# A change to a kernel

A Trainium2 kernel in raw Bass for eight cores. Each change is traced through the code before it is run; then its result is given, and at the end why.

## The inputs

From the reference program:

~~~python
D_MODEL = 1024
BATCH = 16
SEQ = 4096
DEPTH = 1
GRID_W = 64
CTX_LEN = 256
POOL_WIDTH = 512
POOL_WINDOWS = (2, 4, 8, 16)
POOL_GROUPS = len(POOL_WINDOWS)
POOL_GC = POOL_WIDTH // POOL_GROUPS
N_HEADS = 16
N_KV_HEADS = 4
GROUP = N_HEADS // N_KV_HEADS
HEAD_DIM = 64
ATTN_WIDTH = N_HEADS * HEAD_DIM
KV_WIDTH = N_KV_HEADS * HEAD_DIM
WINDOW = 128
Q_BLOCK = 128
ROPE_BASE = 10000.0
ROPE_AXIS_DIM = HEAD_DIM // 2
EPS = 1e-6
NEG_INF = -1e30
SPLITS = (POOL_WIDTH, POOL_WIDTH, ATTN_WIDTH, KV_WIDTH, KV_WIDTH, ATTN_WIDTH, 2 * D_MODEL)
IN_WIDTH = POOL_WIDTH * 2 + ATTN_WIDTH * 2 + KV_WIDTH * 2 + 2 * D_MODEL
K_OFF = 2 * POOL_WIDTH + ATTN_WIDTH
V_OFF = K_OFF + KV_WIDTH
kernel_name = "hybrid_pool_window_gqa_dit_block"
def setup_inputs(seed: int = 0) -> dict:
    key = jax.random.key(seed)
    ks = jax.random.split(key, 16)
    f32 = jnp.float32
    nrm = lambda k, shp, s: jax.random.normal(k, shp, f32) * s
    return {
        "x": nrm(ks[0], (BATCH, SEQ, D_MODEL), 1.0),
        "c": nrm(ks[1], (BATCH, D_MODEL), 1.0),
        "ctx": nrm(ks[2], (BATCH, CTX_LEN, D_MODEL), 1.0),
        "c_ctx": nrm(ks[3], (D_MODEL,), 1.0),
        "w_mod": nrm(ks[4], (DEPTH, D_MODEL, 3 * D_MODEL), 0.5 * D_MODEL ** -0.5),
        "b_mod": nrm(ks[5], (DEPTH, 3 * D_MODEL), 0.02),
        "norm_pre_g": 1.0 + nrm(ks[6], (DEPTH, D_MODEL), 0.05),
        "norm_post_g": 1.0 + nrm(ks[7], (DEPTH, D_MODEL), 0.05),
        "w_in": nrm(ks[8], (DEPTH, D_MODEL, IN_WIDTH), D_MODEL ** -0.5),
        "pool_w": nrm(ks[9], (DEPTH, POOL_GROUPS, POOL_GC, POOL_GC), POOL_GC ** -0.5),
        "pool_scale": 0.5 + nrm(ks[10], (DEPTH, POOL_WIDTH), 0.1),
        "sink": nrm(ks[11], (DEPTH, N_HEADS), 0.5),
        "w_branch_a": nrm(ks[12], (DEPTH, POOL_WIDTH, D_MODEL), POOL_WIDTH ** -0.5),
        "w_branch_b": nrm(ks[13], (DEPTH, ATTN_WIDTH, D_MODEL), ATTN_WIDTH ** -0.5),
        "w_out": nrm(ks[14], (DEPTH, D_MODEL, D_MODEL), D_MODEL ** -0.5),
    }
~~~

## The kernel

This version passes the check below. Parts that the changes do not touch are left out, as marked.

~~~python
import numpy as np
from contextlib import ExitStack
import concourse.bass as bass
import concourse.mybir as mybir
from concourse.ap import AP
from concourse.bass_utils import run_bass_kernel_spmd
F32 = mybir.dt.float32
BF16 = mybir.dt.bfloat16
AF = mybir.ActivationFunctionType
ALU = mybir.AluOpType
D = 1024
NCORES = 8
BPC = 2
CTX = 256
EPS = 1e-6
BIG = 3.0e38
NWB = 11
POOL_WINDOWS = (2, 4, 8, 16)
ENGINES = ("pe", "act", "dve", "pool", "sp")
class Buf:
    __slots__ = ("name", "last_w", "readers", "excl", "touch")
    def __init__(self, name, excl=False):
        self.name = name
        self.last_w = None
        self.readers = []
        self.touch = 0
        self.excl = excl
class Tracker:
    def __init__(self):
        self.ops = {e: [] for e in ENGINES}
        self.count = {}
        self.known = {e: {} for e in ENGINES}
        self.snap = {}
        self.opn = 0
    def _need(self, eng, ev, waits):
# ... lines 36 to 42 left out
        if val > self.count.get(key, 0):
            raise RuntimeError(f"pending event {ev} needed by {eng}")
        waits[key] = max(waits.get(key, 0), val)
    def _apply_waits(self, eng, waits):
        kn = self.known[eng]
        for key, val in waits.items():
# ... lines 49 to 51 left out
            if sn:
                for k2, v2 in sn.items():
                    if kn.get(k2, 0) < v2:
                        kn[k2] = v2
    def emit(self, eng, fn, reads=(), writes=(), inc=True, dma_sem=None):
        waits = {}
        self.opn += 1
# ... lines 59 to 87 left out
        for b in writes:
            b.last_w = ev
            b.readers = []
        self.ops[eng].append((sorted(waits.items()), fn, incspec))
        return ev
    def barrier(self):
        allv = dict(self.count)
        for eng in ENGINES:
# ... lines 96 to 102 left out
            if waits:
                self.ops[eng].append((sorted(waits.items()), None, None))
    def final_wait(self, eng, keys):
        waits = {k: self.count[k] for k in keys if self.count.get(k, 0) > 0}
        self._apply_waits(eng, waits)
        self.ops[eng].append((sorted(waits.items()), None, None))
    def replay_engine(self, eng, eobj, sems):
        for waits, fn, incspec in self.ops[eng]:
            for key, val in waits:
                eobj.wait_ge(sems[key], val)
            if fn is None:
                continue
            ins = fn(eobj)
            if incspec is not None:
                ins.then_inc(sems[incspec[0]], incspec[1])
def rope_tables(L):
    nt = L // 128
    t = np.arange(L)
    freqs = (10000.0 ** (-np.arange(16, dtype=np.float64) / 16.0)).astype(np.float32)
    out = np.zeros((128, 2, L), np.float64)
    for a, pos in enumerate((t // 64, t % 64)):
        ang = (freqs[:, None] * pos.astype(np.float32)[None, :]).astype(np.float32).astype(np.float64)
        for g in range(4):
            out[32 * g + 16 * a:32 * g + 16 * a + 16, 0] = np.cos(ang)
            out[32 * g + 16 * a:32 * g + 16 * a + 16, 1] = np.sin(ang)
    return np.ascontiguousarray(out.reshape(128, 2, nt, 128).transpose(2, 0, 1, 3).reshape(nt, 128, 256).astype(np.float32))
def edge_tables():
    out = np.ones((2, 4, 8), np.float64)
    for g, w in enumerate(POOL_WINDOWS):
        h = w // 2
        for c in range(8):
            if c < h:
                out[0, g, c] = w / (c + h)
            back = 8 - c
            if back < h:
                out[1, g, c] = w / (back + h)
    return np.ascontiguousarray(np.broadcast_to(out.reshape(1, 64), (128, 64)).astype(np.float32))
def mask_tables():
    kk = np.arange(128)[:, None]
    qq = np.arange(128)[None, :]
    m = np.zeros((128, 2, 128), np.float32)
    m[:, 0, :] = np.where(qq <= kk, BIG, 0.0)
    m[:, 1, :] = np.where(kk <= qq, BIG, 0.0)
    return m.reshape(128, 256)
def build_program(L, STOP=0):
    NT = L // 128
    nc = bass.Bass("TRN2", target_bir_lowering=False, dynamic_dma_scratch_size=2048)
    def din(name, shape):
        return nc.dram_tensor(name, list(shape), F32, kind="ExternalInput").ap()
    x_d = din("x", [BPC, L, D])
    ctx_d = din("ctx", [BPC, CTX, D])
    cT_d = din("cT", [128, 32])
    win_d = din("w_in", [NWB, 128, 4096])
    wa_d = din("w_a", [128, 4096])
    wb_d = din("w_b", [128, 8192])
    wout_d = din("w_o", [128, 8192])
    poolw_d = din("pool_w", [128, 512])
    wmod_d = din("w_mod", [6, 128, 4096])
    bmodT_d = din("b_modT", [128, 24])
# ... lines 162 to 165 left out
    sink_d = din("sink", [1, 16])
    rope_d = din("rope", [NT, 128, 256])
    wxa_d = din("w_xaT", [128, 4096])
    edge_d = din("edge", [128, 64])
    mask_d = din("mask", [128, 256])
    y_d = nc.dram_tensor("y", [BPC, L, D], F32, kind="ExternalOutput").ap()
    ggs_d = nc.dram_tensor("gg_scr", [BPC, D], F32, kind="ExternalOutput").ap()
    tr = Tracker()
    E = tr.emit
    es = ExitStack()
    semkeys = list(ENGINES)
    def pstep(t):
        return t[:].ap[0][0]
    def view(t, off, dims):
        a = t[:]
        return AP(a.tensor, a.offset + off, [[a.ap[0][0], 128]] + [list(d) for d in dims])
    def pview(t, p0, pn, off, dims):
        a = t[p0:p0 + pn]
        return AP(a.tensor, a.offset + off, [[a.ap[0][0], pn]] + [list(d) for d in dims])
    with es:
        def view2(t):
            a = t[:].bitcast(BF16)
            return AP(a.tensor, a.offset, [list(a.ap[0]), [1024, 8], [1, 1024]])
        def sb(name, shape, dt, stack=es):
            return stack.enter_context(nc.sbuf_tensor("s_" + name, list(shape), dt))
        W = sb("W", [128, NWB, 8, 512], BF16)
        Wa = sb("Wa", [128, 4, D], BF16)
        wmf = [sb(f"wmf{i}", [128, 8, 512], F32) for i in range(2)]
        Wb, Wo = [view2(t) for t in wmf]
        ident = sb("ident", [128, 128], BF16)
        ident4 = sb("ident4", [4, 4], F32)
        edge = sb("edge", [128, 2, 4, 8], F32)
        maskb = sb("maskb", [128, 2, 128], BF16)
        mh = sb("mh", [128, 1], F32)
        gs = sb("gs", [128, 32], F32)
        sh = sb("sh", [128, 32], F32)
        gg = sb("gg", [128, D], F32)
        esink = sb("esink", [128, 16], F32)
        NR = 4
        NH = 4
        NS = 4
        kTc = [sb(f"kTc{i}", [128, 2, CTX], BF16) for i in range(2)]
        vc = [sb(f"vc{i}", [128, 2, 4, 66], BF16) for i in range(2)]
        xs_ = [sb(f"xt{i}", [128, D], F32) for i in range(2)]
        xr = sb("xr", [128, D], F32)
        ropet = sb("ropet", [128, 2, 128], F32)
        xsb = sb("xsb", [128, D], BF16)
        hT = [sb(f"hT{i}", [128, 8, 128], BF16) for i in range(NH)]
        qT = [sb(f"qT{i}", [128, 2, 4, 128], BF16) for i in range(2)]
        scr = [sb(f"scr{i}", [128, 512], F32) for i in range(NS)]
        ub = sb("ub", [128, 512], F32)
        kT = [sb(f"kT{i}", [128, 2, 128], BF16) for i in range(NR)]
        Vr = [sb(f"Vr{i}", [128, 4, 66], BF16) for i in range(NR)]
        XW = NR * 128 + 16
        xp = sb("xp", [128, 4, XW], BF16)
        sA = sb("sA", [128, 4, 142], F32)
        sB = sb("sB", [128, 3, 140], F32)
        ttmp = sb("ttmp", [128, 512], BF16)
        Gb = sb("Gb", [128, D], BF16)
        Ga = sb("Ga", [128, 512], BF16)
        Tm = [sb(f"Tm{i}", [128, 512], BF16) for i in range(2)]
        PT = sb("PT", [128, 5, 4, 512], BF16)
        ya = sb("ya", [128, 512], BF16)
        yb = sb("yb", [128, D], BF16)
        hTc = AP(yb[:].tensor, yb[:].offset, [list(yb[:].ap[0]), [128, 8], [1, 128]])
        ybT = sb("ybT", [128, 8, 128], BF16)
        mg = sb("mg", [128, D], BF16)
        mgT = sb("mgT", [128, 8, 128], BF16)
        small = sb("small", [128, 48], F32)
        NPB = 8
        pbank = [es.enter_context(nc.psum_tensor(f"pb{i}", [128, 512], F32)) for i in range(NPB)]
        pbuf = [Buf(f"pb{i}", excl=True) for i in range(NPB)]
        def _lru(bufs):
            i = min(range(len(bufs)), key=lambda j: bufs[j].touch)
            tr.opn += 1
            bufs[i].touch = tr.opn
            return i
        def next_bank():
            i = _lru(pbuf)
            return pbank[i], pbuf[i]
        B = {}
        def bf(name):
            if name not in B:
                B[name] = Buf(name)
            return B[name]
        dma_sems = []
        def dsem(name):
            if name not in dma_sems:
                dma_sems.append(name)
            return name
        E("pool", lambda e: e.memset(mh[:], -0.5), writes=[bf("mh")])
        def ld(dst_ap, src_ap, bname):
            s_ = dsem("d_" + bname)
            E("sp", lambda e: e.dma_start(out=dst_ap, in_=src_ap), writes=[bf(bname)], dma_sem=s_)
        tmp_off = [0]
        def early(n):
            a = tmp_off[0]
            tmp_off[0] += n
            return xr[:, a:a + n]
# ... lines 265 to 270 left out
        EARLY = [bf(n) for n in ("sinkb", "cT", "sc", "mT", "bmodT", "gpreT", "grow0")]
        def make_ident(t, n, nm):
            E("pool", lambda e: e.memset(t[:], 0.0), writes=[bf(nm)])
            E("pool", lambda e: e.affine_select(out=t[:], in_=t[:], pattern=[[-1, n]], compare_op=ALU.not_equal,
                                                fill=1.0, base=0, channel_multiplier=1),
              reads=[bf(nm)], writes=[bf(nm)])
        make_ident(ident4, 4, "ident4")
        make_ident(ident, 128, "ident")
        def f32_blocks(t, off):
            a = t[:].bitcast(F32)
            return AP(a.tensor, a.offset + off, [list(a.ap[0]), [1, 4096]])
        def f32_at(t, off, k, n):
            a = t[:].bitcast(F32)
            return AP(a.tensor, a.offset + off + k * 512, [list(a.ap[0]), [1, n]])
        wm_home = {0: (wmf[0], None), 1: (wmf[1], None), 2: (W, 7), 3: (W, 9), 4: (wmf[0], None), 5: (wmf[1], None)}
        def wm_bufs(blk):
            return [bf(f"wmf{blk % 2}")] if wm_home[blk][1] is None else [bf(f"W{wm_home[blk][1] + i}") for i in range(2)]
        def wm_rhs(blk, k):
            t, b0 = wm_home[blk]
            return t[:, k, :] if b0 is None else f32_at(t, b0 * 2048, k, 512)
        def load_wmod(blk, q):
            t, b0 = wm_home[blk]
            dst = view(t, 0, [[1, 4096]]) if b0 is None else f32_blocks(t, b0 * 2048)
            E(q, lambda e: e.dma_start(out=dst, in_=wmod_d[blk]), writes=wm_bufs(blk), dma_sem=dsem(f"d_wm{blk}"))
        def load_cast(dst, src, bname, reads=(), also=()):
            E("pool", lambda e: e.dma_start(out=dst, in_=src), reads=reads, writes=[bf(bname)] + list(also), dma_sem=dsem("d_c" + bname))
        def load_w(blk, reads=()):
            load_cast(view(W, blk * 4096, [[1, 4096]]), win_d[blk], f"W{blk}", reads=reads)
        def flat2(t):
            a = t[:].bitcast(BF16)
            return AP(a.tensor, a.offset, [list(a.ap[0]), [1, 8192]])
        def mod_mm(blk):
            pg, pgb = next_bank()
            for k in range(8):
                E("pe", lambda e, k=k: e.matmul(out=pg[0:4, :], lhsT=sc[:, k * 4:(k + 1) * 4], rhs=wm_rhs(blk, k),
                                                start=(k == 0), stop=(k == 7)),
                  reads=wm_bufs(blk) + [bf("sc")], writes=[pgb], inc=(k == 7))
            return pg, pgb
        def mod_row(blk, pg, pgb):
            mr, mrb = scr[blk % 2][0:4, :], bf(f"scr{blk % 2}")
            E("dve", lambda e: e.tensor_copy(out=mr, in_=pg[0:4, :]), reads=[pgb], writes=[mrb])
# ... lines 312 to 339 left out
        def mod_end():
            E("dve", lambda e: e.tensor_copy(out=sh[:], in_=mT[:, 0:32]), reads=[bf("mT")], writes=[bf("sh")])
            E("dve", lambda e: e.scalar_tensor_tensor(out=view(gs, 0, [[4, 8], [1, 4]]), in0=view(mT, 32, [[4, 8], [1, 4]]), scalar=1.0,
                                                      in1=view(gpreT, 0, [[1, 8], [0, 4]]), op0=ALU.add, op1=ALU.mult),
              reads=[bf("mT"), bf("gpreT")], writes=[bf("gs")])
            E("dve", lambda e: e.tensor_scalar_mul(out=gs[:], in0=gs[:], scalar1=32.0), reads=[bf("gs")], writes=[bf("gs")])
        def weights_a():
            load_w(0, reads=[bf("W7")])
            load_cast(view(PT, 0, [[1, 4096]]), wxa_d, "wxaT")
            load_w(2)
            load_w(3)
        def weights_b():
            load_wmod(4, "pool")
            load_wmod(5, "pool")
            load_w(4)
            load_w(5)
            load_w(6)
            load_cast(view(maskb, 0, [[1, 256]]), mask_d, "maskb")
        def weights_c():
            load_w(7)
            load_cast(view(Wa, 0, [[1, 4096]]), wa_d, "Wa", also=[bf("st2"), bf("st3")])
            load_w(8)
        def weights_d():
            load_cast(flat2(wmf[0]), wb_d, "wmf0")
            load_w(9)
            load_w(10)
            load_cast(flat2(wmf[1]), wout_d, "wmf1")
        def load_gg(b):
            E("sp", lambda e: e.dma_start(out=gg[:], in_=ggs_d[b:b + 1, :].partition_broadcast(128)),
              reads=[bf("ggs0"), bf("ggs1")], writes=[bf("gg")], dma_sem=dsem("d_gg"))
        TT = BPC * NT
# ... lines 371 to 373 left out
        def next_scr():
            j = scr_n[0] % NS
            scr_n[0] += 1
            return scr[j], bf(f"scr{j}")
        def make_wp():
            for g in range(4):
                E("dve", lambda e, g=g: e.scalar_tensor_tensor(out=mg[:, g * 128:(g + 1) * 128], in0=scr[3][:, g * 128:(g + 1) * 128],
                                                               scalar=-1.0 / POOL_WINDOWS[g], in1=scr[2][:, g * 128:(g + 1) * 128],
                                                               op0=ALU.mult, op1=ALU.mult),
                  reads=[bf("scr2"), bf("scr3")], writes=[bf("Wp")])
        def fold_pool():
            for k in range(8):
                pb, pbb = next_bank()
                for g in range(4):
                    E("pe", lambda e, k=k, g=g, pb=pb: e.matmul(out=pb[:, g * 128:(g + 1) * 128], lhsT=view(PT, g * 1024 + k * 128, [[1, 128]]),
                                                                rhs=mg[:, g * 128:(g + 1) * 128], start=True, stop=True),
                      reads=[bf("wxaT"), bf("Wp")], writes=[pbb], inc=(g == 3))
                if k % 2 == 0:
                    E("act", lambda e, k=k, pb=pb: e.activation(out=W[:, 1, k, :], in_=pb[:, :], func=AF.Copy), reads=[pbb], writes=[bf("W1")])
                else:
                    E("dve", lambda e, k=k, pb=pb: e.tensor_copy(out=W[:, 1, k, :], in_=pb[:, :]), reads=[pbb], writes=[bf("W1b")])
        for j in range(NR):
            E("pool", lambda e, j=j: e.memset(Vr[j][:, :, 64:66], 1.0), writes=[bf(f"Vr{j}")])
        for j in range(BPC):
            E("pool", lambda e, j=j: e.memset(vc[j % 2][:, :, :, 64:66], 1.0), writes=[bf(f"vc{j % 2}_0"), bf(f"vc{j % 2}_1")])
        loads_n = [0]
        norms_n = [0]
        def load_item(kind, j):
            slot = loads_n[0] % 2
            loads_n[0] += 1
            src = ctx_d[j // 2, (j % 2) * 128:(j % 2 + 1) * 128, :] if kind == "ctx" else x_d[j // NT, (j % NT) * 128:(j % NT + 1) * 128, :]
            E("sp", lambda e: e.dma_start(out=xs_[slot][:], in_=src), writes=[bf(f"xt{slot}")], dma_sem=dsem(f"d_x{slot}"))
        def load_rope(t):
            E("sp", lambda e: e.dma_start(out=view(ropet, 0, [[1, 256]]), in_=rope_d[t % NT]), writes=[bf("ropet")], dma_sem=dsem("d_rope"))
        def norm_src():
            slot = norms_n[0] % 2
            return xs_[slot][:], bf(f"xt{slot}")
        def norm_sq(src=None):
            xt, xb = src or norm_src()
            E("act", lambda e: e.activation(out=xsb[:], in_=xt, func=AF.Square, accum_out=small[:, 0:1]),
              reads=[xb], writes=[bf("xsb"), bf("ss")])
        def norm_rs():
            E("dve", lambda e: e.tensor_scalar_add(out=small[:, 1:2], in0=small[:, 0:1], scalar1=c_eps1), reads=[bf("ss")], writes=[bf("ssb")])
            E("pool", lambda e: e.tensor_tensor(out=small[:, 2:3], in0=small[:, 1:2], in1=mh[:], op=ALU.pow),
              reads=[bf("ssb"), bf("mh")], writes=[bf("rstd")])
        def norm_sc(src=None):
            xt, xb = src or norm_src()
            if src is None:
                norms_n[0] += 1
            E("act", lambda e: e.activation(out=xsb[:], in_=xt, func=AF.Copy, scale=small[:, 2:3]),
              reads=[xb, bf("rstd")], writes=[bf("xsb")])
        def norm_front(src=None):
            norm_sq(src)
            norm_rs()
            norm_sc(src)
        STAGE = [(PT, 2048, "st0"), (PT, 3072, "st1"), (Wa, 0, "st2"), (Wa, 1024, "st3")]
        def staged(i):
            t, off, nm = STAGE[i]
            a = t[:].bitcast(F32)
            return AP(a.tensor, a.offset + off, [list(a.ap[0]), [1, D]]), bf(nm)
        def load_staged(i, src, reads=()):
            dst, b_ = staged(i)
            E("sp", lambda e: e.dma_start(out=dst, in_=src), reads=reads, writes=[b_], dma_sem=dsem(f"d_st{i}"))
        def yb_bufs(k):
            return [bf(f"yb{k // 2}_{2 * (k % 2) + r}") for r in range(2)]
        FRONT = 3
        ALL_YB = [b for k in range(8) for b in yb_bufs(k)]
        def turn(dst, src, rd, wr, sem):
            E("sp", lambda e: e.dma_start(out=dst, in_=src, transpose=True), reads=rd, writes=wr, dma_sem=dsem(sem))
        def turn_pe(src, rds, ks=range(8)):
            pb, pbb = next_bank()
            tp = pb[:].bitcast(BF16)
            for k in ks:
                E("pe", lambda e, k=k: e.transpose(out=tp[:, k * 128:(k + 1) * 128], in_=src[:, k * 128:(k + 1) * 128], identity=ident[:]),
                  reads=rds[k] + [bf("ident")], writes=[pbb], inc=(k == ks[-1]))
            return tp, pbb
        def norm_mod(dst, nm, j, src=None, srcb=None, also=False, ks=range(8)):
            for k in ks:
                E("dve", lambda e, k=k: e.tensor_scalar(out=dst[:, k, :], in0=(dst[:, k, :] if src is None else src[:, k * 128:(k + 1) * 128]),
                                                        scalar1=gs[:, k * 4 + j:k * 4 + j + 1], scalar2=sh[:, k * 4 + j:k * 4 + j + 1],
                                                        op0=ALU.mult, op1=ALU.add),
                  reads=[bf(f"{nm}_{k}") if src is None else srcb, bf("gs"), bf("sh")], writes=[bf(f"{nm}_{k}")] + (also(k) if also else []))
        def turn_lat(t):
            if t > FRONT:
                turn(hT[t % NH][:], xsb[:], [bf("xsb")], [bf(f"hT{t % NH}_{k}") for k in range(8)], f"d_thT{t % NH}")
# ... lines 459 to 466 left out
        CT = [(hTc, "hTc"), (ybT[:], "ybTc")]
        def ct_also(j, k=None):
            if j:
                return [bf("ybT")]
            return ALL_YB if k is None else yb_bufs(k)
        def turn_front(dst, names, also=()):
            tp, tpb = turn_pe(xsb, [[bf("xsb")]] * 8)
            flat = AP(dst.tensor, dst.offset, [list(dst.ap[0]), [1, D]])
            E("act", lambda e: e.activation(out=flat, in_=tp, func=AF.Copy), reads=[tpb], writes=[bf(n) for n in names] + list(also))
        def turn_ctx(j):
            h, hn = CT[j]
            turn_front(h, [f"{hn}_{k}" for k in range(8)], ct_also(j))
        def mod_ctx(j):
            h, hn = CT[j]
            norm_mod(h, hn, 2, also=lambda k: ct_also(j, k))
        def tok_cols(pb, pbb, h, hn, wblk, c0, n, last=True, also=()):
            for k in range(8):
                E("pe", lambda e, k=k: e.matmul(out=pb[:, c0:c0 + n], lhsT=h[:, k, :], rhs=W[:, wblk, k, c0:c0 + n],
                                                start=(k == 0), stop=(k == 7)),
                  reads=[bf(f"{hn}_{k}"), bf(f"W{wblk}")] + list(also), writes=[pbb], inc=(k == 7 and last))
        def feat_cols(pb, pbb, h, hn, wblk, nch=4, last=True, also=()):
            for c in range(nch):
                for k in range(8):
                    E("pe", lambda e, c=c, k=k: e.matmul(out=pb[:, c * 128:(c + 1) * 128], lhsT=W[:, wblk, k, c * 128:(c + 1) * 128], rhs=h[:, k, :],
                                                         start=(k == 0), stop=(k == 7)),
                      reads=[bf(f"{hn}_{k}"), bf(f"W{wblk}")] + list(also), writes=[pbb], inc=(k == 7 and c == nch - 1 and last))
        def tok_block(t, wblk):
            pb, pbb = next_bank()
            tok_cols(pb, pbb, hT[t % NH], f"hT{t % NH}", wblk, 0, 512)
            return pb, pbb
        def feat_block(t, wblk, also=()):
            pb, pbb = next_bank()
            feat_cols(pb, pbb, hT[t % NH], f"hT{t % NH}", wblk, also=also)
            return pb, pbb
        def kv_mm(h, hn, also=()):
            pb, pbb = next_bank()
            feat_cols(pb, pbb, h, hn, 0, nch=2, last=False)
            tok_cols(pb, pbb, h, hn, 0, 256, 256, also=also)
            return pb, pbb
        def P_kv(t):
            pb, pbb = kv_mm(hT[t % NH], f"hT{t % NH}")
            r = t % NR
            rp, rpb = ropet, bf("ropet")
            E("act", lambda e: e.activation(out=Vr[r][:, :, 0:64], in_=view(pb, 256, [[64, 4], [1, 64]]), func=AF.Copy),
              reads=[pbb], writes=[bf(f"Vr{r}")])
            s, sb_ = next_scr()
            E("dve", lambda e: e.tensor_tensor(out=view(s, 0, [[128, 2], [1, 128]]), in0=view(pb, 0, [[128, 2], [1, 128]]),
                                               in1=view(rp, 0, [[0, 2], [1, 128]]), op=ALU.mult), reads=[pbb, rpb], writes=[sb_])
            E("dve", lambda e: e.tensor_tensor(out=view(s, 256, [[128, 2], [1, 128]]), in0=view(pb, 128, [[-128, 2], [1, 128]]),
                                               in1=view(rp, 128, [[0, 2], [1, 128]]), op=ALU.mult), reads=[pbb, rpb], writes=[sb_])
            for x in range(2):
                E("pool", lambda e, x=x: e.tensor_tensor(out=kT[r][:, x, :], in0=s[:, x * 128:(x + 1) * 128], in1=s[:, 256 + x * 128:384 + x * 128],
                                                         op=(ALU.subtract if x == 0 else ALU.add)), reads=[sb_], writes=[bf(f"kT{r}")])
        def ctx_kv(b, j):
            h, hn = CT[j]
            pb, pbb = kv_mm(h, hn, also=ct_also(j))
            E("act", lambda e: e.activation(out=vc[b % 2][:, j, :, 0:64], in_=view(pb, 256, [[64, 4], [1, 64]]), func=AF.Copy),
              reads=[pbb], writes=[bf(f"vc{b % 2}_{j}")])
            E("act", lambda e: e.activation(out=kTc[b % 2][:, :, j * 128:(j + 1) * 128], in_=view(pb, 0, [[128, 2], [1, 128]]), func=AF.Copy),
              reads=[pbb], writes=[bf(f"kTc{b % 2}_{j}")])
        def xpv(off, g0, ng, n):
            return view(xp, g0 * XW + off, [[XW, ng], [1, n]])
        def P_xa(t):
            pb, pbb = feat_block(t, 1, also=[bf("W1b")])
            r = t % NR
            E("act", lambda e: e.activation(out=xpv(8 + r * 128, 0, 4, 128), in_=view(pb, 0, [[128, 4], [1, 128]]), func=AF.Copy),
              reads=[pbb], writes=[bf(f"xp{r}")])
            if r == NR - 1 and (t + 1) % NT:
                E("pool", lambda e: e.tensor_copy(out=xpv(0, 0, 4, 8), in_=xpv(NR * 128, 0, 4, 8)), reads=[bf(f"xp{r}")], writes=[bf("xpl")])
            if r == 0:
                if t % NT:
                    E("pool", lambda e: e.tensor_copy(out=xpv(8 + NR * 128, 0, 4, 8), in_=xpv(8, 0, 4, 8)), reads=[bf("xp0")], writes=[bf("xpr")])
                else:
                    E("pool", lambda e: e.memset(xpv(0, 0, 4, 8), 0.0), writes=[bf("xpl")])
        def P_q(t):
            q = qT[t % 2]
            rp, rpb = ropet, bf("ropet")
            def mul(pbx, pbxb, cs):
                s, sb_ = next_scr()
                E("dve", lambda e: e.tensor_tensor(out=view(s, 0, [[128, 4], [1, 128]]), in0=view(pbx, 0, [[128, 4], [1, 128]]),
                                                   in1=view(rp, cs * 128, [[0, 4], [1, 128]]), op=ALU.mult), reads=[pbxb, rpb], writes=[sb_])
                return s, sb_
            def comb(x, a, b_, op):
                E("pool", lambda e: e.tensor_tensor(out=view(q, x * 512, [[1, 512]]), in0=a[0][:], in1=b_[0][:], op=op),
                  reads=[a[1], b_[1]], writes=[bf(f"qT{t % 2}_{x}")])
# ... lines 552 to 560 left out
            yield
        def gb(t, nb):
            pb, pbb = tok_block(t, 4 + nb)
            E("act", lambda e: e.activation(out=ttmp[:], in_=pb[:, :], func=AF.Tanh, scale=0.5), reads=[pbb], writes=[bf("ttmp")])
            E("dve", lambda e: e.scalar_tensor_tensor(out=Gb[:, nb * 512:(nb + 1) * 512], in0=ttmp[:], scalar=1.0, in1=pb[:, :],
                                                      op0=ALU.add, op1=ALU.mult),
              reads=[bf("ttmp"), pbb], writes=[bf(f"Gb{nb}")])
        def ga(t):
            pb, pbb = feat_block(t, 6)
            E("act", lambda e: e.activation(out=ttmp[:], in_=pb[:, :], func=AF.Tanh, scale=0.5), reads=[pbb], writes=[bf("ttmp")])
            E("dve", lambda e: e.scalar_tensor_tensor(out=Ga[:], in0=ttmp[:], scalar=1.0, in1=pb[:, :], op0=ALU.add, op1=ALU.mult),
              reads=[bf("ttmp"), pbb], writes=[bf("Ga")])
        def pool1(t):
# ... lines 574 to 579 left out
            def av(g0, ng, off, n):
                return view(sA, g0 * 142 + off, [[142, ng], [1, n]])
            def bv(g0, ng, off, n):
                return view(sB, (g0 - 1) * 140 + off, [[140, ng], [1, n]])
            def add(out, x, y, reads, writes):
                E("pool", lambda e: e.tensor_tensor(out=out, in0=x, in1=y, op=ALU.add), reads=reads, writes=writes)
            add(av(0, 4, 0, 142), xpv(o - 8, 0, 4, 142), xpv(o - 7, 0, 4, 142), rd, [a])
            add(bv(1, 3, 0, 140), av(1, 3, 0, 140), av(1, 3, 2, 140), [a], [b_])
            add(av(2, 2, 0, 136), bv(2, 2, 0, 136), bv(2, 2, 4, 136), [b_], [a])
            add(bv(3, 1, 0, 128), av(3, 1, 0, 128), av(3, 1, 8, 128), [a], [b_])
            res = [(av(0, 1, 7, 128), a), (bv(1, 1, 6, 128), b_), (av(2, 1, 4, 128), a), (bv(3, 1, 0, 128), b_)]
            if i == 0 or i == NT - 1:
                sd = 0 if i == 0 else 1
                c0 = 0 if i == 0 else 120
                offs = [av(0, 1, 7 + c0, 8), bv(1, 1, 6 + c0, 8), av(2, 1, 4 + c0, 8), bv(3, 1, c0, 8)]
                for g in range(4):
                    E("pool", lambda e, g=g, v=offs[g]: e.tensor_tensor(out=v, in0=v, in1=view(edge, (sd * 4 + g) * 8, [[8, 1], [1, 8]]), op=ALU.mult),
                      reads=[res[g][1], bf("edge")], writes=[res[g][1]])
            return res
        def pool2(t, res):
            r = t % NR
            for g in range(4):
                E("dve", lambda e, g=g: e.scalar_tensor_tensor(out=view(ya, g * 128, [[128, 1], [1, 128]]), in0=xpv(8 + r * 128, g, 1, 128),
                                                               scalar=float(POOL_WINDOWS[g]), in1=res[g][0], op0=ALU.mult, op1=ALU.subtract),
                  reads=[bf(f"xp{r}"), res[g][1]], writes=[bf(f"ya{g}")] + ([bf("ya")] if g == 0 else []))
            E("dve", lambda e: e.tensor_tensor(out=ya[:], in0=ya[:], in1=Ga[:], op=ALU.mult),
              reads=[bf(f"ya{g}") for g in range(4)] + [bf("Ga")], writes=[bf("ya")] + [bf(f"ya{g}") for g in range(4)])
        def blocks_of(t):
            i = t % NT
            out = []
            if i > 0:
                out.append(("lat", (t - 1) % NR, 0))
            out.append(("lat", t % NR, None))
            if i < NT - 1:
                out.append(("lat", (t + 1) % NR, 1))
            out += [("ctx", 0, None), ("ctx", 1, None)]
            return out
        def visit(t, jb):
            kind, idx, mk = blocks_of(t)[jb]
            b = (t // NT) % 2
            q = qT[t % 2]
            banks = [next_bank() for g in range(4)]
            for x in range(2):
                for g in range(4):
                    if kind == "lat":
                        lk, kb = pview(kT[idx], 32 * g, 32, x * 128, [[1, 128]]), bf(f"kT{idx}")
                    else:
                        lk, kb = pview(kTc[b], 32 * g, 32, x * CTX + idx * 128, [[1, 128]]), bf(f"kTc{b}_{idx}")
                    rq = pview(q, 32 * g, 32, x * 512, [[1, 512]])
                    E("pe", lambda e, lk=lk, rq=rq, g=g, x=x: e.matmul(out=banks[g][0][:, :], lhsT=lk, rhs=rq, start=(x == 0), stop=(x == 1)),
                      reads=[kb, bf(f"qT{t % 2}_{x}")], writes=[banks[g][1]], inc=(x == 1))
            for g in range(4):
                E("act", lambda e, g=g: e.activation(out=PT[:, jb, g, :], in_=banks[g][0][:, :], func=AF.Exp, scale=0.125),
                  reads=[banks[g][1]], writes=[bf(f"PT{jb}_{g}")] + ([bf(f"st{jb - 2}")] if t == 0 and jb in (2, 3) else []))
        def mask(t, jb):
            mk = blocks_of(t)[jb][2]
            if mk is None:
                return
            for hh in range(2):
                v = view(PT, (jb * 4 + 2 * hh) * 512, [[128, 8], [1, 128]])
                bs = [bf(f"PT{jb}_{2 * hh}"), bf(f"PT{jb}_{2 * hh + 1}")]
                E("dve", lambda e, v=v: e.tensor_tensor(out=v, in0=v, in1=view(maskb, mk * 128, [[0, 8], [1, 128]]), op=ALU.min),
                  reads=bs + [bf("maskb")], writes=bs)
        def pv(t, g):
            bl = blocks_of(t)
            b = (t // NT) % 2
            ob, obb = next_bank()
            for r in range(4):
                for jb, (kind, idx, mk) in enumerate(bl):
                    if kind == "lat":
                        rv, vb_ = pview(Vr[idx], 0, 128, g * 66, [[1, 65]]), bf(f"Vr{idx}")
                    else:
                        rv, vb_ = pview(vc[b], 0, 128, (idx * 4 + g) * 66, [[1, 65]]), bf(f"vc{b}_{idx}")
                    E("pe", lambda e, r=r, jb=jb, rv=rv: e.matmul(out=ob[:, r * 128:r * 128 + 65], lhsT=PT[:, jb, g, r * 128:(r + 1) * 128], rhs=rv,
                                                                 start=(jb == 0), stop=(jb == len(bl) - 1)),
                      reads=[bf(f"PT{jb}_{g}"), vb_], writes=[obb], inc=(r == 3 and jb == len(bl) - 1))
            dn, rc = 8 + 4 * g, 24 + 4 * g
            E("dve", lambda e: e.tensor_tensor(out=small[:, dn:dn + 4], in0=view(ob, 64, [[128, 4]]), in1=esink[:, 4 * g:4 * g + 4], op=ALU.add),
              reads=[obb, bf("esink")], writes=[bf(f"den{g}")])
            E("dve", lambda e: e.reciprocal(out=small[:, rc:rc + 4], in_=small[:, dn:dn + 4]), reads=[bf(f"den{g}")], writes=[bf(f"rec{g}")])
            for r in range(4):
                co = (4 * g + r) * 64
                E("dve", lambda e, r=r, co=co: e.scalar_tensor_tensor(out=yb[:, co:co + 64], in0=ob[:, r * 128:r * 128 + 64],
                                                                     scalar=small[:, rc + r:rc + r + 1], in1=Gb[:, co:co + 64],
                                                                     op0=ALU.mult, op1=ALU.mult),
                  reads=[obb, bf(f"rec{g}"), bf(f"Gb{g // 2}")], writes=[bf(f"yb{g}_{r}")])
        def do_ybT(t):
            if t >= FRONT:
                turn(ybT[:], yb[:], ALL_YB, [bf("ybT")], "d_tyb")
            else:
                tp, tpb = turn_pe(yb, [yb_bufs(c) for c in range(8)])
                E("dve", lambda e: e.tensor_copy(out=view(ybT, 0, [[1, 1024]]), in_=tp), reads=[tpb], writes=[bf("ybT")])
        tm_n = [0]
        def gm(t, wblk):
            j = tm_n[0] % 2
            tm_n[0] += 1
            pb, pbb = tok_block(t, wblk)
            E("act", lambda e: e.activation(out=Tm[j][:], in_=pb[:, :], func=AF.Tanh, scale=0.5), reads=[pbb], writes=[bf(f"Tm{j}")])
            return Tm[j], bf(f"Tm{j}")
        def gate_mul(tm, pb, pbb, s, sb_):
            E("dve", lambda e: e.scalar_tensor_tensor(out=s[:], in0=tm[0][:], scalar=1.0, in1=pb[:, :], op0=ALU.add, op1=ALU.mult),
              reads=[tm[1], pbb], writes=[sb_])
            return s, sb_
        def A_mm(tm, rd):
            pa, pab = next_bank()
            for k in range(4):
# ... lines 686 to 688 left out
            return gate_mul(tm, pa, pab, ub, bf("ub"))
        def B_mm(tm, rd, u):
            pbk, pbkb = next_bank()
            for k in range(8):
# ... lines 693 to 698 left out
        def do_mgT(t):
            if t >= FRONT - 1:
                turn(mgT[:], mg[:], [bf("mg0"), bf("mg1")], [bf("mgT")], "d_tmg")
            else:
                tp, tpb = turn_pe(mg, [[bf(f"mg{c // 4}")] for c in range(8)])
                E("act", lambda e: e.activation(out=view(mgT, 0, [[1, 1024]]), in_=tp, func=AF.Copy), reads=[tpb], writes=[bf("mgT")])
        def turn_mg_half(h):
            tp, tpb = turn_pe(mg, [[bf(f"mg{c // 4}")] for c in range(8)], ks=range(4 * h, 4 * h + 4))
            E("act", lambda e: e.activation(out=view(hT[TT % NH], h * 512, [[1, 512]]), in_=tp[:, h * 512:(h + 1) * 512], func=AF.Copy),
              reads=[tpb], writes=[bf(f"hT{TT % NH}_{k}") for k in range(4 * h, 4 * h + 4)])
# ... lines 709 to 738 left out
        def load_res(t):
            E("sp", lambda e: e.dma_start(out=xr[:], in_=x_d[t // NT, (t % NT) * 128:(t % NT + 1) * 128, :]), writes=[bf("xr0"), bf("xr1")] + (EARLY if t == 0 else []),
              dma_sem=dsem("d_xr"))
        def out_mm(t, nb, src=mgT, nm=None):
            pb, pbb = next_bank()
            for k in range(8):
# ... lines 745 to 753 left out
        def out_stat(t):
            E("dve", lambda e: e.scalar_tensor_tensor(out=small[:, 5:6], in0=small[:, 3:4], scalar=c_eps2, in1=small[:, 4:5], op0=ALU.add, op1=ALU.add),
              reads=[bf("ss2_0"), bf("ss2_1")], writes=[bf("ss2s")])
            E("pool", lambda e: e.tensor_tensor(out=small[:, 6:7], in0=small[:, 5:6], in1=mh[:], op=ALU.pow),
              reads=[bf("ss2s"), bf("mh")], writes=[bf("r2")])
        def out_evac(t, so):
            for nb in range(2):
                s, sb_ = so[nb]
                E("dve", lambda e, nb=nb, s=s: e.scalar_tensor_tensor(out=xr[:, nb * 512:(nb + 1) * 512], in0=s[:], scalar=small[:, 6:7],
                                                                    in1=xr[:, nb * 512:(nb + 1) * 512], op0=ALU.mult, op1=ALU.add),
                  reads=[sb_, bf("r2"), bf(f"xr{nb}")], writes=[bf(f"xr{nb}")])
            E("sp", lambda e: e.dma_start(out=y_d[t // NT, (t % NT) * 128:(t % NT + 1) * 128, :], in_=xr[:]), reads=[bf("xr0"), bf("xr1")], writes=[bf("xr0"), bf("xr1")],
              dma_sem=dsem("d_y"))
        seq = [("ctx", 0), ("ctx", 1)] + [("lat", t) for t in range(2, TT)]
        seq_n = [0]
        def next_load():
            if seq_n[0] < len(seq):
                load_item(*seq[seq_n[0]])
                seq_n[0] += 1
        def start_loads():
            next_load()
            next_load()
        def period(p):
            hasA, hasG, hasP, hasO = 0 <= p < TT, 0 <= p - 1 < TT, 0 <= p + 1 < TT, 0 <= p - 2 < TT
            nxt = p >= 0 and p + 2 < TT
            nb = len(blocks_of(p)) if hasA else 0
            visits = iter(range(nb))
            pend = []
            def vis():
                for m in pend:
                    mask(p, m)
                pend.clear()
                jb = next(visits, None)
                if jb is not None:
                    visit(p, jb)
                    pend.append(jb)
            if p == 1:
                load_gg(0)
            if hasO:
                load_res(p - 2)
            vis()
            if hasP:
                P_kv(p + 1)
            if hasG:
                tm = gm(p - 1, 7)
            vis()
            if hasG:
                u = A_mm(tm, 0)
            if hasO:
                so = [out_mm(p - 2, nb_) for nb_ in range(2)]
                out_stat(p - 2)
                if (p - 1) % NT == 0 and p - 1 < TT:
                    load_gg((p - 1) // NT)
            vis()
            if hasP:
                P_xa(p + 1)
            if hasG:
                tm = gm(p - 1, 8)
            vis()
            if hasO:
                out_evac(p - 2, so)
            if nxt:
                norm_sq()
            q = P_q(p + 1) if hasP else iter(())
            next(q, None)
            if nxt:
                norm_rs()
            next(q, None)
# ... lines 822 to 937 left out
        for k in list(ENGINES) + dma_sems:
            sems[k] = es.enter_context(nc.semaphore(k))
        with nc.Block() as block:
            @block.sync
            def _(e):
                tr.replay_engine("sp", e, sems)
            @block.scalar
            def _(e):
                tr.replay_engine("act", e, sems)
            @block.vector
            def _(e):
                tr.replay_engine("dve", e, sems)
            @block.gpsimd
            def _(e):
                tr.replay_engine("pool", e, sems)
            @block.tensor
            def _(e):
                tr.replay_engine("pe", e, sems)
# ... lines 956 to 959 left out
    def split_halves(a, nr):
        a = a.reshape(D, 4, nr, 2, 2, 16)
        return a.transpose(0, 4, 2, 1, 3, 5).reshape(D, -1)
# ... lines 963 to 972 left out
    def blocks(a):
        n = a.shape[1] // 512
        return f(a.reshape(8, 128, n, 512).transpose(2, 1, 0, 3).reshape(n, 128, 4096))
    def rows(a):
        return f(a.reshape(-1, 128, a.shape[1]).transpose(1, 0, 2).reshape(128, -1))
# ... lines 978 to 997 left out
_PROGRAMS = {}
def kernel_impl(x, c, ctx, c_ctx, w_mod, b_mod, norm_pre_g, norm_post_g, w_in, pool_w, pool_scale,
                sink, w_branch_a, w_branch_b, w_out):
    x = np.asarray(x, dtype=np.float32)
    c = np.asarray(c, dtype=np.float32)
    ctx = np.asarray(ctx, dtype=np.float32)
    c_ctx = np.asarray(c_ctx, dtype=np.float32)
    Bn, L, _ = x.shape
# ... lines 1006 to 1009 left out
    for core in range(NCORES):
        bs = slice(core * BPC, (core + 1) * BPC)
# ... lines 1012 to 1026 left out
def kernel(**inputs):
    return kernel_impl(**inputs)
~~~

## The check

Each version is built for the chip and then run in the instruction-level simulator with its race detector on. The run must end, and the outputs must be finite and agree with the reference within bounds. A version can fail by a data race, a semaphore race, a deadlock, NaN or inf, wrong values, a read of memory that it has not written, or a refusal by the build. The simulator fills memory that was never written with NaN and refuses most reads of bytes that still belong to an earlier tile.

## Change 1, to the kernel above

~~~diff
--- before.py
+++ after.py
@@ -138,12 +138,14 @@
                 out[1, g, c] = w / (back + h)
     return np.ascontiguousarray(np.broadcast_to(out.reshape(1, 64), (128, 64)).astype(np.float32))
 def mask_tables():
-    kk = np.arange(128)[:, None]
-    qq = np.arange(128)[None, :]
-    m = np.zeros((128, 2, 128), np.float32)
-    m[:, 0, :] = np.where(qq <= kk, BIG, 0.0)
-    m[:, 1, :] = np.where(kk <= qq, BIG, 0.0)
-    return m.reshape(128, 256)
+    p = np.arange(128)[:, None]
+    q = np.arange(128)[None, :]
+    lo = p < 64
+    m = np.zeros((128, 256), np.float32)
+    m[:, 0:128] = np.where(np.where(lo, p <= q, q <= p), BIG, 0.0)
+    m[:, 128:192] = np.where(lo & (q[:, 0:64] <= p), BIG, 0.0)
+    m[:, 192:256] = np.where(~lo & (p <= q[:, 64:128]), BIG, 0.0)
+    return m
 def build_program(L, STOP=0):
     NT = L // 128
     nc = bass.Bass("TRN2", target_bir_lowering=False, dynamic_dma_scratch_size=2048)
@@ -202,6 +204,7 @@
         gg = sb("gg", [128, D], F32)
         esink = sb("esink", [128, 16], F32)
         NR = 4
+        NV = 3
         NH = 4
         NS = 4
         kTc = [sb(f"kTc{i}", [128, 2, CTX], BF16) for i in range(2)]
@@ -214,8 +217,10 @@
         qT = [sb(f"qT{i}", [128, 2, 4, 128], BF16) for i in range(2)]
         scr = [sb(f"scr{i}", [128, 512], F32) for i in range(NS)]
         ub = sb("ub", [128, 512], F32)
-        kT = [sb(f"kT{i}", [128, 2, 128], BF16) for i in range(NR)]
-        Vr = [sb(f"Vr{i}", [128, 4, 66], BF16) for i in range(NR)]
+        kTo = sb("kTo", [128, 2, 128], BF16)
+        kTp = sb("kTp", [128, NV, 2, 128], BF16)
+        Vr = [sb(f"Vr{i}", [128, 4, 66], BF16) for i in range(NV)]
+        VA = sb("VA", [128, 4, 66], BF16)
         XW = NR * 128 + 16
         xp = sb("xp", [128, 4, XW], BF16)
         sA = sb("sA", [128, 4, 142], F32)
@@ -392,8 +397,10 @@
                     E("act", lambda e, k=k, pb=pb: e.activation(out=W[:, 1, k, :], in_=pb[:, :], func=AF.Copy), reads=[pbb], writes=[bf("W1")])
                 else:
                     E("dve", lambda e, k=k, pb=pb: e.tensor_copy(out=W[:, 1, k, :], in_=pb[:, :]), reads=[pbb], writes=[bf("W1b")])
-        for j in range(NR):
-            E("pool", lambda e, j=j: e.memset(Vr[j][:, :, 64:66], 1.0), writes=[bf(f"Vr{j}")])
+        def v_ones(j):
+            E("pool", lambda e: e.memset(Vr[j][:, :, 64:66], 1.0), writes=[bf(f"Vr{j}")])
+        for j in range(NV):
+            v_ones(j)
         for j in range(BPC):
             E("pool", lambda e, j=j: e.memset(vc[j % 2][:, :, :, 64:66], 1.0), writes=[bf(f"vc{j % 2}_0"), bf(f"vc{j % 2}_1")])
         loads_n = [0]
@@ -503,20 +510,50 @@
             feat_cols(pb, pbb, h, hn, 0, nch=2, last=False)
             tok_cols(pb, pbb, h, hn, 0, 256, 256, also=also)
             return pb, pbb
+        zeroed = set()
+        def khalf(t, h):
+            sl = (t + 1 - h) % NV
+            return sl * 256 + 64 * h, bf(f"kh{h}_{sl}")
+        def V_edges(t):
+            i, o = t % NT, (t - 1) % NV
+            prev, nxt = Vr[o], Vr[(t + 1) % NV]
+            pb_, nb_ = bf(f"Vr{o}"), bf(f"Vr{(t + 1) % NV}")
+            def half(dst, h, src, rd, wr):
+                d = pview(dst, 64 * h, 64, 0, [[1, 264]])
+                if src is None:
+                    E("dve", lambda e: e.memset(d, 0.0), writes=[wr])
+                else:
+                    sp_ = pview(src, 64 * h, 64, 0, [[1, 264]])
+                    E("dve", lambda e: e.tensor_copy(out=d, in_=sp_), reads=[rd], writes=[wr])
+            half(VA, 1, prev if i > 0 else None, pb_, bf("VA"))
+            half(VA, 0, nxt if i < NT - 1 else None, nb_, bf("VA"))
+            half(prev, 1, nxt if i < NT - 1 else None, nb_, pb_)
+            if i == 0:
+                half(prev, 0, None, None, pb_)
+            if i in (0, NT - 1):
+                zeroed.add(o)
         def P_kv(t):
             pb, pbb = kv_mm(hT[t % NH], f"hT{t % NH}")
             r = t % NR
             rp, rpb = ropet, bf("ropet")
-            E("act", lambda e: e.activation(out=Vr[r][:, :, 0:64], in_=view(pb, 256, [[64, 4], [1, 64]]), func=AF.Copy),
-              reads=[pbb], writes=[bf(f"Vr{r}")])
+            if t % NV in zeroed:
+                zeroed.discard(t % NV)
+                v_ones(t % NV)
+            E("act", lambda e: e.activation(out=Vr[t % NV][:, :, 0:64], in_=view(pb, 256, [[64, 4], [1, 64]]), func=AF.Copy),
+              reads=[pbb], writes=[bf(f"Vr{t % NV}")])
             s, sb_ = next_scr()
             E("dve", lambda e: e.tensor_tensor(out=view(s, 0, [[128, 2], [1, 128]]), in0=view(pb, 0, [[128, 2], [1, 128]]),
                                                in1=view(rp, 0, [[0, 2], [1, 128]]), op=ALU.mult), reads=[pbb, rpb], writes=[sb_])
             E("dve", lambda e: e.tensor_tensor(out=view(s, 256, [[128, 2], [1, 128]]), in0=view(pb, 128, [[-128, 2], [1, 128]]),
                                                in1=view(rp, 128, [[0, 2], [1, 128]]), op=ALU.mult), reads=[pbb, rpb], writes=[sb_])
+            (o0, b0), (o1, b1) = khalf(t, 0), khalf(t, 1)
+            def comb(out, x, dims, wr):
+                E("pool", lambda e: e.tensor_tensor(out=out, in0=view(s, x * 128, dims), in1=view(s, 256 + x * 128, dims),
+                                                    op=(ALU.subtract if x == 0 else ALU.add)), reads=[sb_], writes=wr)
             for x in range(2):
-                E("pool", lambda e, x=x: e.tensor_tensor(out=kT[r][:, x, :], in0=s[:, x * 128:(x + 1) * 128], in1=s[:, 256 + x * 128:384 + x * 128],
-                                                         op=(ALU.subtract if x == 0 else ALU.add)), reads=[sb_], writes=[bf(f"kT{r}")])
+                comb(view(kTp, o0 + x * 128, [[o1 - o0, 2], [1, 64]]), x, [[64, 2], [1, 64]], [b0, b1])
+            for x in range(2):
+                comb(kTo[:, x, :], x, [[1, 128]], [bf("kTo")])
         def ctx_kv(b, j):
             h, hn = CT[j]
             pb, pbb = kv_mm(h, hn, also=ct_also(j))
@@ -604,50 +641,67 @@
                   reads=[bf(f"xp{r}"), res[g][1]], writes=[bf(f"ya{g}")] + ([bf("ya")] if g == 0 else []))
             E("dve", lambda e: e.tensor_tensor(out=ya[:], in0=ya[:], in1=Ga[:], op=ALU.mult),
               reads=[bf(f"ya{g}") for g in range(4)] + [bf("Ga")], writes=[bf("ya")] + [bf(f"ya{g}") for g in range(4)])
-        def blocks_of(t):
-            i = t % NT
-            out = []
-            if i > 0:
-                out.append(("lat", (t - 1) % NR, 0))
-            out.append(("lat", t % NR, None))
-            if i < NT - 1:
-                out.append(("lat", (t + 1) % NR, 1))
-            out += [("ctx", 0, None), ("ctx", 1, None)]
-            return out
+        BLOCKS = (("own", 0), ("ctx", 0), ("near", 0), ("far", 0), ("ctx", 1))
         def visit(t, jb):
-            kind, idx, mk = blocks_of(t)[jb]
-            b = (t // NT) % 2
+            kind, idx = BLOCKS[jb]
+            i, b = t % NT, (t // NT) % 2
+            prev = t - 1 if i > 0 else t
+            nxt = t + 1 if i < NT - 1 else t
             q = qT[t % 2]
             banks = [next_bank() for g in range(4)]
+            def score(g, x, out, lk, rq, kb):
+                E("pe", lambda e: e.matmul(out=out, lhsT=lk, rhs=rq, start=(x == 0), stop=(x == 1)),
+                  reads=kb + [bf(f"qT{t % 2}_{x}")], writes=[banks[g][1]], inc=(x == 1))
             for x in range(2):
                 for g in range(4):
-                    if kind == "lat":
-                        lk, kb = pview(kT[idx], 32 * g, 32, x * 128, [[1, 128]]), bf(f"kT{idx}")
+                    pbk = banks[g][0]
+                    edge_tile = kind == "near" and prev + 2 != nxt
+                    if kind == "far" or edge_tile:
+                        n = 512 if edge_tile else 256
+                        for h in range(2):
+                            o, kb = khalf((nxt, prev)[h] if edge_tile else (prev, nxt)[h], h)
+                            rq = [[1, 512]] if edge_tile else [[128, 4], [1, 64]]
+                            score(g, x, pbk[64 * h:64 * h + 64, 0:n], pview(kTp, 32 * g, 32, o + x * 128, [[1, 64]]),
+                                  pview(q, 32 * g, 32, x * 512 + (0 if edge_tile else 64 * h), rq), [kb])
+                        continue
+                    if kind == "own":
+                        lk, kb = pview(kTo, 32 * g, 32, x * 128, [[1, 128]]), [bf("kTo")]
+                    elif kind == "near":
+                        lk, kb = pview(kTp, 32 * g, 32, khalf(nxt, 0)[0] + x * 128, [[1, 128]]), [khalf(nxt, 0)[1], khalf(prev, 1)[1]]
                     else:
-                        lk, kb = pview(kTc[b], 32 * g, 32, x * CTX + idx * 128, [[1, 128]]), bf(f"kTc{b}_{idx}")
-                    rq = pview(q, 32 * g, 32, x * 512, [[1, 512]])
-                    E("pe", lambda e, lk=lk, rq=rq, g=g, x=x: e.matmul(out=banks[g][0][:, :], lhsT=lk, rhs=rq, start=(x == 0), stop=(x == 1)),
-                      reads=[kb, bf(f"qT{t % 2}_{x}")], writes=[banks[g][1]], inc=(x == 1))
+                        lk, kb = pview(kTc[b], 32 * g, 32, x * CTX + idx * 128, [[1, 128]]), [bf(f"kTc{b}_{idx}")]
+                    score(g, x, pbk[:, :], lk, pview(q, 32 * g, 32, x * 512, [[1, 512]]), kb)
+            if kind == "far":
+                for g in range(4):
+                    E("act", lambda e, g=g: e.activation(out=view(PT, (jb * 4 + g) * 512, [[128, 4], [1, 64]]), in_=view(banks[g][0], 0, [[64, 4], [1, 64]]),
+                                                         func=AF.Exp, scale=0.125),
+                      reads=[banks[g][1]], writes=[bf(f"PT{jb}_{g}")] + ([bf(f"st{jb - 2}")] if t == 0 else []))
+                return
             for g in range(4):
                 E("act", lambda e, g=g: e.activation(out=PT[:, jb, g, :], in_=banks[g][0][:, :], func=AF.Exp, scale=0.125),
                   reads=[banks[g][1]], writes=[bf(f"PT{jb}_{g}")] + ([bf(f"st{jb - 2}")] if t == 0 and jb in (2, 3) else []))
         def mask(t, jb):
-            mk = blocks_of(t)[jb][2]
-            if mk is None:
-                return
+            kind = BLOCKS[jb][0]
+            parts = {"near": [(0, 0, 0, 128)], "far": [(64, 0, 192, 64), (0, 0, 128, 64)]}.get(kind, [])
             for hh in range(2):
-                v = view(PT, (jb * 4 + 2 * hh) * 512, [[128, 8], [1, 128]])
+                o = (jb * 4 + 2 * hh) * 512
                 bs = [bf(f"PT{jb}_{2 * hh}"), bf(f"PT{jb}_{2 * hh + 1}")]
-                E("dve", lambda e, v=v: e.tensor_tensor(out=v, in0=v, in1=view(maskb, mk * 128, [[0, 8], [1, 128]]), op=ALU.min),
-                  reads=bs + [bf("maskb")], writes=bs)
+                for co, ci, cm, n in parts:
+                    E("dve", lambda e, co=co, ci=ci, cm=cm, n=n, o=o: e.tensor_tensor(
+                        out=view(PT, o + co, [[128, 8], [1, n]]), in0=view(PT, o + ci, [[128, 8], [1, n]]),
+                        in1=view(maskb, cm, [[0, 8], [1, n]]), op=ALU.min),
+                      reads=bs + [bf("maskb")], writes=bs)
         def pv(t, g):
-            bl = blocks_of(t)
+            bl = BLOCKS
             b = (t // NT) % 2
             ob, obb = next_bank()
             for r in range(4):
-                for jb, (kind, idx, mk) in enumerate(bl):
-                    if kind == "lat":
-                        rv, vb_ = pview(Vr[idx], 0, 128, g * 66, [[1, 65]]), bf(f"Vr{idx}")
+                for jb, (kind, idx) in enumerate(bl):
+                    if kind == "near":
+                        rv, vb_ = pview(VA, 0, 128, g * 66, [[1, 65]]), bf("VA")
+                    elif kind != "ctx":
+                        sl = (t if kind == "own" else t - 1) % NV
+                        rv, vb_ = pview(Vr[sl], 0, 128, g * 66, [[1, 65]]), bf(f"Vr{sl}")
                     else:
                         rv, vb_ = pview(vc[b], 0, 128, (idx * 4 + g) * 66, [[1, 65]]), bf(f"vc{b}_{idx}")
                     E("pe", lambda e, r=r, jb=jb, rv=rv: e.matmul(out=ob[:, r * 128:r * 128 + 65], lhsT=PT[:, jb, g, r * 128:(r + 1) * 128], rhs=rv,
@@ -776,7 +830,7 @@
         def period(p):
             hasA, hasG, hasP, hasO = 0 <= p < TT, 0 <= p - 1 < TT, 0 <= p + 1 < TT, 0 <= p - 2 < TT
             nxt = p >= 0 and p + 2 < TT
-            nb = len(blocks_of(p)) if hasA else 0
+            nb = len(BLOCKS) if hasA else 0
             visits = iter(range(nb))
             pend = []
             def vis():
@@ -794,6 +848,8 @@
             vis()
             if hasP:
                 P_kv(p + 1)
+            if hasA:
+                V_edges(p)
             if hasG:
                 tm = gm(p - 1, 7)
             vis()
~~~

### Trace

**Step 1. The hunks.**
- `mask_tables`: new layout. Columns 0:128 near mask, 128:192 and 192:256 the two far masks.
- `NV = 3`; `kT` ring replaced by `kTo` (single) and `kTp` [128,3,2,128]; `Vr` has 3 slots; new `VA`.
- `v_ones(j)`: Pool memset of `Vr[j][:, :, 64:66]`.
- `khalf`, `V_edges` (DVE copies and memsets on `VA`, `Vr[o]`), `zeroed`.
- `P_kv`: V into `Vr[t%3]`; four Pool combines into `kTp` (names `kh{h}_{sl}`) and `kTo`.
- `BLOCKS` fixed to own, ctx0, near, far, ctx1; `visit` gains 64-partition matmuls; far Exp writes 64 of each 128 columns.
- `mask`, `pv` use the new layout; `period` always makes 5 visits and calls `V_edges(p)` after `P_kv(p+1)`.

**Step 2. Space.** K: 2048 B becomes 512 + 1536 = 2048 B. V: 4×528 becomes 3×528 + 528. No growth.

**Step 3. kTp addressing.** `khalf(t,0)` is slot (t+1)%3, columns 0:64; `khalf(t,1)` is slot t%3, columns 64:128. Slot (t+2)%3 therefore holds the low half of t+1 and the high half of t−1, since (t−1)%3 = (t+2)%3. The near `lk` reads 128 columns there and names both `kh0` and `kh1` of that slot.
The step `o1 - o0`: t=0 gives 64−256 = −192; t=1 gives 320−512 = −192; t=2 gives 576−0 = 576. The highest element is 576+128+63 = 767, inside 768. The lowest is 256−192 = 64. The source `[[64,2],[1,64]]` matches half for half.

**Step 4. Are K values still alive when read?** In period p the order is visit own, `P_kv(p+1)`, `V_edges(p)`, ctx0, near, far.
- Own reads `kTo` before `P_kv(p+1)` overwrites it; the name `kTo` is in both the reads and the writes.
- `P_kv(p+1)` writes low(p+1) at slot (p+2)%3, over low(p−2), and high(p+1) at (p+1)%3, over high(p−2). Both are dead.
- Far reads low(p−1) at slot p%3 and high(p+1) at (p+1)%3. Both are live.
- t=0: prev=0, nxt=1, `edge_tile` true. Near reads low(1), high(0); far reads low(0), high(1). All were written by `P_kv(0)` and `P_kv(1)`.
- t=31: prev=30, nxt=31; `P_kv(32)` overwrites tile 29's halves only. low(31), high(30), low(30), high(31) survive.
- t=63 has no `P_kv(64)` and reads only tiles 62 and 63.

**Step 5. Near mask.** Partitions 0:64 hold next-tile keys k=p, which the old code allowed for `kk <= qq`; the new table gives `p <= q`. Partitions 64:128 hold previous-tile keys k=p, allowed for `qq <= kk`; the table gives `q <= p`. Both match.

**Step 6. Far block.** h=0: low(prev) keys against queries 0:64 (`rq` offset 0, `[[128,4],[1,64]]`) into partitions 0:64, columns 0:256. h=1: high(next) keys against queries 64:128 into partitions 64:128. Low previous keys need q ≤ k < 64 and high next keys need q ≥ k ≥ 64, so no allowed pair is dropped.
The Exp reads columns 0:256 on all 128 partitions, all written, and writes columns 0:64 of each 128 in `PT`.
Mask part (64,0,192,64) writes columns 64:128 as min(columns 0:64, mask 192:256): zero on low partitions, `p <= q` on high. Part (0,0,128,64) then masks columns 0:64 in place: `q <= p` on low, zero on high. The emit order is right, both name `bs` in reads and writes, and input and output of the first part are disjoint. Columns 64:128 are written before `pv` reads them, provided the pending mask is emitted first. Visits and masks after the fourth `vis()` lie in the left-out part of `period`; interior tiles already made five visits.

**Step 7. Do the two halves clear each other's PSUM bits?** For each g the bank receives h=0 start, h=1 start, and later both stops. The Trainium skill, "PSUM — Partial Sum Buffer", states that a first matmul clears bits only on the quadrants it writes and that groups in different quadrants of one bank are independent. Quadrants 0–1 and 2–3 are disjoint, so each sum survives on the chip's rule.
Collision: both halves use row tile 32g and differ in column tile (0, 64). The same page says different column tiles may access one bank together, while different row tiles may not. Each g has its own bank. The output start 64 and operand start 32g are among 0/32/64/96.

**Step 8. Semaphore increments on PE.** `inc=(x == 1)` now fires for both halves. `last_w` of the bank becomes the h=1, x=1 event, which the Exp waits on. The Trainium skill, "TensorE: Matmul & The Clock Gate", states matmuls start and end in program order, so that increment covers h=0. Each increment goes through the tracker; the counting lines of `emit` are left out.

**Step 9. V assembly, interior tile.** `VA` high = V(p−1) high, `VA` low = V(p+1) low, matching near. Then `Vr[o]` high = V(p+1) high while its low stays V(p−1) low, matching far with `sl = (t-1) % NV`. The read of `prev` high precedes its overwrite, and `pb_` is named in both. Is `Vr[o]` needed as own? `pv(p−1)` read it in period p−1, and the write waits on those readers by name. Own uses `Vr[p%3]`, untouched. The copies cover 264 columns, ones included, and keep the same partitions on both sides (start 0 or 64). `P_kv(p+1)` writes slot (p+1)%3, the far buffer of tile p−1, after `pv(p−1)`; this rests on `pv(p)` being emitted inside period p, in left-out lines, as `PT` being single-buffered requires.

**Step 10. Edge tiles.**
- t=0: `VA` high zeroed; `Vr[2]` high from `Vr[1]`, low zeroed. `Vr[2]` had only its ones written, and is now fully written before `pv(0)`. `Vr[1]` is complete from `v_ones` and `P_kv(1)`. Zeroed rows add nothing to the numerator or the denominator, and their scores are finite. `zeroed={2}`; `P_kv(2)` restores the ones.
- t=31: o=0; `VA` low zeroed, `Vr[0]` high zeroed; `zeroed={0}`. `P_kv(33)` in period 32 restores slot 0.
- t=32: o=1, nxt=`Vr[0]`, restored earlier in the same period. `zeroed={1}`; `P_kv(34)` restores it. V(32) in slot 2 is left alone.
- `v_ones` and the ACT copy share the name `Vr{j}`, so they are ordered.

**Step 11. Staging in PT.** `st0` and `st1` are fp32 offsets 2048 and 3072, i.e. bf16 4096 and 6144, blocks jb=2 and 3. Both Exp paths add `st{jb-2}` at t=0. Block 4, now used at t=0, starts at bf16 8192, past the staging.

**Step 12. Weighing.** No printed line gives a fault: addresses, masks, lifetimes and the ones columns agree on first, middle and last tiles. The riskiest new access is the pair of open accumulation groups in one bank, closed by `pbk[64 * h:64 * h + 64, 0:n]` placing them on disjoint quadrants. What remains open is the builder's acceptance of these tiled matmuls and the unseen tail of `period`. The version is expected to pass.

Verdict before the run: it passes the check (chance of passing: 76 in 100).

### Result

The version passed the check. It also gave the right result on a Trainium2 chip.

## Why change 1 passed

A near version failed with a data race:

~~~text
RaceCondition: Serialization hazard (Pool instruction with Q7 core 4 writing SBUF partitions 64-79 then Pool instruction with Q7 core 0 writing SBUF partitions 64-79): the earlier instruction is Pool instruction #48 and engine Pool is only synchronized with Pool instructions through #47 when the current instruction issues; two Q7 cores both reading, or both writing, the same 16 SBUF partitions at the same time can corrupt data and hang the Pool engine (seen on trn2 hardware). Make the Pool engine wait for the earlier instruction's completion before it issues the current one.
Earlier instruction:
[cut]
~~~

From that version to this one:

~~~diff
--- before.py
+++ after.py
@@ -522,8 +522,8 @@
                 d = pview(dst, 64 * h, 64, 0, [[1, 264]])
                 if src is None:
-                    E("pool", lambda e: e.memset(d, 0.0), writes=[wr])
+                    E("dve", lambda e: e.memset(d, 0.0), writes=[wr])
                 else:
                     sp_ = pview(src, 64 * h, 64, 0, [[1, 264]])
-                    E("pool", lambda e: e.tensor_copy(out=d, in_=sp_), reads=[rd], writes=[wr])
+                    E("dve", lambda e: e.tensor_copy(out=d, in_=sp_), reads=[rd], writes=[wr])
             half(VA, 1, prev if i > 0 else None, pb_, bf("VA"))
             half(VA, 0, nxt if i < NT - 1 else None, nb_, bf("VA"))
~~~

The fragile place is `half` in `V_edges`: `pview(dst, 64 * h, 64, 0, [[1, 264]])` starts at partition 64 when h=1. The passing version issues it with `E("dve", ...)`. The Pool instructions that the change adds (`v_ones`, `comb`) span 128 partitions from partition 0.

The near version issued `half` on Pool. The deciding rule comes from the message: two Q7 cores must not both read, or both write, the same 16 partitions at once, so the later instruction must wait for the earlier one's completion. The tracker orders by buffer name, and `VA` shares no name with `kTo` or `kTp`.

The printed part of the message, which is cut, does not show the pair. It is likely the last `comb` into `kTo` in `P_kv(1)` (core 4, #48), followed by the memset of `half(VA, 1, ...)` at t=0 (core 0). That memset has no reads and writes only `VA`, which has no earlier writer, so it waits on nothing.

The Trainium skill, "GPSIMD Engine Reference", says consecutive Pool instructions are no barrier between cores. The message has core 0 writing partitions 64-79, likely because the operand starts at 64. The near version on a chip: not run.

The trace in hindsight. The forecast was right. Steps 3 to 10 (addresses, lifetimes, masks, ones columns) carried it. The trace recorded `V_edges` as DVE work but never asked why the engine mattered, and it ranked the two PSUM groups riskiest, so the hazard that broke the near version went unexamined.

One false line, step 3: "The lowest is 256−192 = 64" holds only where `t % 3` is 0, as at t=0; where it is 2, as at t=2, `o0` is 0, which is still in bounds.

Steps 6, 8 and 9 rested on left-out lines of `period` and `emit`. The build, the simulator pass and the right result on the chip settle the tiled matmuls and the tail of `period` for these inputs.

To carry over. When a change adds an instruction on a partition range that starts above 0, check its engine. On Pool, check that it waits for the preceding Pool instructions touching those partitions even when the buffers differ, because a name-based tracker emits no such wait.
